# A change to a kernel

A Trainium2 kernel in Tile for eight cores. Each change is traced through the code before it is run; then its result is given, and at the end why.

## The inputs

From the reference program:

~~~python
D_MODEL = 2048
BATCH = 1
SEQ = 256
DEPTH = 1
SG_GROUPS = 8
SG_GROUP_DIM = 128
SG_WIDTH = SG_GROUPS * SG_GROUP_DIM
SG_CHUNK = 128
N_HEADS = 8
N_KV_HEADS = 2
HEAD_DIM = 128
Q_PER_KV = N_HEADS // N_KV_HEADS
Q_WIDTH = N_HEADS * HEAD_DIM
KV_WIDTH = N_KV_HEADS * HEAD_DIM
WINDOW = 128
BLOCK = 128
ROPE_THETA = 500000.0
ROT_DIM = HEAD_DIM // 4
N_BRANCHES = 2
D_FF = 5632
CONV_WIDTH = 3
EPS = 1e-6
MASK_VALUE = -1e30
IN_WIDTH = 2 * SG_WIDTH + Q_WIDTH + 2 * KV_WIDTH + N_BRANCHES * D_MODEL
kernel_name = "hybrid_sgmlp_swa_sink_convffn_block"
_drawn_inputs = setup_float32
def setup_float32(seed: int = 0) -> dict:
    key = jax.random.key(0)
    ks = jax.random.split(key, 20)
    f32 = jnp.float32
    def nrm(k, shape, scale):
        return jax.random.normal(k, shape, f32) * scale
    def gain(k, n):
        return 1.0 + 0.05 * jax.random.normal(k, (DEPTH, n), f32)
    return {
        "x": nrm(ks[0], (BATCH, SEQ, D_MODEL), 1.0),
        "norm_mix_pre": gain(ks[1], D_MODEL),
        "w_in": nrm(ks[2], (DEPTH, D_MODEL, IN_WIDTH), D_MODEL ** -0.5),
        "sg_ln_g": gain(ks[3], SG_WIDTH),
        "sg_ln_b": nrm(ks[4], (DEPTH, SG_WIDTH), 0.02),
        "sg_w": nrm(ks[5], (DEPTH, SG_GROUPS, SG_CHUNK, SG_CHUNK), SG_CHUNK ** -0.5),
        "sg_b": 1.0 + nrm(ks[6], (DEPTH, SG_GROUPS, SG_CHUNK), 0.05),
        "attn_sink": nrm(ks[7], (DEPTH, N_HEADS), 1.0),
        "w_branch_a": nrm(ks[8], (DEPTH, SG_WIDTH, D_MODEL), SG_WIDTH ** -0.5),
        "w_branch_b": nrm(ks[9], (DEPTH, Q_WIDTH, D_MODEL), Q_WIDTH ** -0.5),
        "w_out": nrm(ks[10], (DEPTH, D_MODEL, D_MODEL), D_MODEL ** -0.5),
        "norm_mix_post": gain(ks[11], D_MODEL),
        "norm_ffn_pre": gain(ks[12], D_MODEL),
        "w_up": nrm(ks[13], (DEPTH, D_MODEL, 2 * D_FF), D_MODEL ** -0.5),
        "conv_w": nrm(ks[14], (DEPTH, CONV_WIDTH, 2 * D_FF), CONV_WIDTH ** -0.5),
        "conv_b": nrm(ks[15], (DEPTH, 2 * D_FF), 0.01),
        "w_down": nrm(ks[16], (DEPTH, D_FF, D_MODEL), D_FF ** -0.5),
        "norm_ffn_post": gain(ks[17], D_MODEL),
    }
def setup_float32(seed=0):
    import zlib
    import numpy as np
    out = dict(_drawn_inputs(seed))
    spreads = {}
    factors = {'sg_ln_b': 5.192, 'attn_sink': 42.656, 'conv_b': 6.996}
    for name, (base, spread) in spreads.items():
        noise = np.random.default_rng([zlib.crc32(name.encode()), seed]).standard_normal(out[name].shape)
        drawn = base * np.exp(spread * noise) if base else spread * noise
        out[name] = __import__('jax').numpy.asarray(drawn.astype(out[name].dtype))
    for name, factor in factors.items():
        out[name] = (out[name] * factor).astype(out[name].dtype)
    return out
def setup_inputs():
    return {k: jnp.asarray(v).astype(jnp.bfloat16) for k, v in setup_float32(0).items()}
~~~

## The kernel

This version passes the check below.

~~~python
import numpy as np
import ml_dtypes
from concourse import mybir
import concourse.bass as bass
ALL = ("core_a", "core_b", "hbm")
BF = mybir.dt.bfloat16
F32 = mybir.dt.float32
AF = mybir.ActivationFunctionType
OP = mybir.AluOpType
AX = mybir.AxisListType
ET = mybir.EngineType
P = 128
D = 2048
KD = 16
FF = 5632
FC = 704
EPS = 1e-6
def input_shard_spec():
    return {
        "sg_ln_g": (None, ALL),
        "sg_ln_b": (None, ALL),
        "sg_w": (None, ALL, None, None),
        "sg_b": (None, ALL, None),
        "attn_sink": (None, ALL),
        "w_branch_a": (None, None, ALL),
        "w_branch_b": (None, None, ALL),
        "w_out": (None, None, ALL),
        "norm_mix_post": (None, ALL),
        "w_down": (None, None, ALL),
        "norm_ffn_post": (None, ALL),
    }
def _tables():
    pos = np.arange(256, dtype=np.float32)
    inv = np.float32(500000.0) ** (-np.arange(0, 32, 2, dtype=np.float32) / np.float32(32))
    ang = pos[:, None] * inv[None, :].astype(np.float32)
    cos, sin = np.cos(ang), np.sin(ang)
    c = np.concatenate([cos, cos], 1)
    s = np.concatenate([-sin, sin], 1)
    rope = np.stack([c, s], 1).reshape(2, 128, 64).transpose(1, 0, 2).astype(np.float32)
    i = np.arange(128)
    m0 = np.where(i[None, :] > i[:, None], -1e30, 0.0)
    m1 = np.where(i[None, :] < i[:, None], -1e30, 0.0)
    cb = np.concatenate([np.eye(128), m0, m1, np.ones((128, 1))], 1).astype(ml_dtypes.bfloat16)
    cf = np.concatenate([np.eye(128), np.ones((128, 128)), rope.reshape(128, 128), np.full((128, 2), -0.5)], 1)
    return np.ascontiguousarray(cb), np.ascontiguousarray(cf.astype(np.float32))
def kernel(tc, ins, outs):
    nc = tc.nc
    V, A, G, T, S = nc.vector, nc.scalar, nc.gpsimd, nc.tensor, nc.sync
    ds = bass.ds
    cb_np, cf_np = _tables()
    cb_d = nc.inline_tensor(cb_np, name="const_b")
    cf_d = nc.inline_tensor(cf_np, name="const_f")
    w_in, w_up = ins["w_in"], ins["w_up"]
    x_d = ins["x"][0]
    with (
        tc.sbuf_pool(name="sb", bufs=1) as sb,
        tc.psum_pool(name="ps", bufs=8) as psp,
        nc.allow_non_contiguous_dma(reason="column slices"),
    ):
        def st(shape, dt, name, tag=None):
            return sb.tile(shape, dt, name=name, tag=tag or name)
        def bank(shape, dt=F32, name="bank"):
            return psp.tile(shape, dt, name=name, tag="bank")
        xt = [st([P, 2, D], BF, "xt")][0]
        x_r = x_d.rearrange("(t p) d -> p t d", p=P)
        cb = st([P, 385], BF, "cb")
        cf = st([P, 386], F32, "cf")
        S.dma_start(out=cb[:], in_=cb_d[:, :])
        for c, eng in ((0, S), (1, A), (2, S), (3, A)):
            eng.dma_start(out=xt[:, :, c * 512:(c + 1) * 512], in_=x_r[:, :, c * 512:(c + 1) * 512])
        ident, mask0, mask1, ones1 = cb[:, 0:128], cb[:, 128:256], cb[:, 256:384], cb[:, 384:385]
        identf, onesf, rope, mhalf = cf[:, 0:128], cf[:, 128:256], cf[:, 256:384].rearrange("p (t c) -> p t c", t=2), cf[:, 384:386]
        va = st([32, P], BF, "va")
        G.dma_start(out=va[0:16, :], in_=ins["norm_mix_pre"][0].rearrange("(r c) -> r c", c=P))
        G.dma_start(out=va[16:32, :], in_=ins["norm_ffn_pre"][0].rearrange("(r c) -> r c", c=P))
        A.dma_start(out=cf[:], in_=cf_d[:, :])
        ps_ = S.partition_id()
        pg = G.partition_id()
        pv = V.partition_id()
        wtm = [st([P, 8, 320], BF, f"wtm{j}") for j in range(2)]
        wu = st([P, KD, P], BF, "wu")
        wg = [st([P, KD, 256], BF, f"wg{b}") for b in range(2)]
        win_r = w_in[0].rearrange("(k p) c -> p k c", p=P)
        for j in range(2):
            ks = slice(j * 8, j * 8 + 8)
            S.dma_start(out=wtm[j][:, :, 0:128], in_=win_r[:, ks, ds(ps_ * 128 + 1024, 128)])
            S.dma_start(out=wtm[j][:, :, 128:256], in_=win_r[:, ks, ds(ps_ * 128 + 2048, 128)])
            S.dma_start(out=wtm[j][:, :, 256:320], in_=win_r[:, ks, ds(ps_ * 64 + 3072, 64)])
        S.dma_start(out=wu[:], in_=win_r[:, :, ds(ps_ * 128, 128)])
        for b in range(2):
            S.dma_start(out=wg[b][:], in_=win_r[:, :, ds(ps_ * 256 + (3584 + 2048 * b), 256)])
        wbr = [st([P, 8, 256], BF, f"wbr{b}") for b in range(2)]
        S.dma_start(out=wbr[0][:], in_=ins["w_branch_a"][0].rearrange("(k p) c -> p k c", p=P))
        S.dma_start(out=wbr[1][:], in_=ins["w_branch_b"][0].rearrange("(k p) c -> p k c", p=P))
        wo = st([P, KD, 256], BF, "wo")
        S.dma_start(out=wo[:], in_=ins["w_out"][0].rearrange("(k p) c -> p k c", p=P))
        lng = st([P, 2, P], BF, "lng")
        G.dma_start(out=lng[:, 0, :], in_=ins["sg_ln_g"][0:1, :].partition_broadcast(P))
        G.dma_start(out=lng[:, 1, :], in_=ins["sg_ln_b"][0:1, :].partition_broadcast(P))
        sgw = st([P, P], BF, "sgw")
        G.dma_start(out=sgw[:], in_=ins["sg_w"][0, 0])
        sgb = st([1, P], BF, "sgb")
        G.dma_start(out=sgb[:], in_=ins["sg_b"][0])
        sinkb = st([P, 1], BF, "sinkb")
        G.dma_start(out=sinkb[:], in_=ins["attn_sink"][0:1, 0:1].partition_broadcast(P))
        g3b = st([P, 256], BF, "g3b")
        G.dma_start(out=g3b[:], in_=ins["norm_ffn_post"][0:1, :].partition_broadcast(P))
        vb = st([48, P], BF, "vb")
        G.dma_start(out=vb[0:2, :], in_=ins["norm_mix_post"][0].rearrange("(r c) -> r c", c=P))
        G.dma_start(out=vb[2:4, :], in_=ins["norm_ffn_pre"][0, ds(pg * 256, 256)].rearrange("(r c) -> r c", c=P))
        for gv_, off in ((0, 0), (1, FF)):
            for j in range(3):
                o = 4 + (gv_ * 4 + j) * 5
                G.dma_start(out=vb[o:o + 5, :], in_=ins["conv_w"][0, j, ds(pg * FC + off, 640)].rearrange("(r c) -> r c", c=P))
                G.dma_start(out=vb[44 + j:45 + j, gv_ * 64:gv_ * 64 + 64], in_=ins["conv_w"][0, j:j + 1, ds(pg * FC + (off + 640), 64)])
            o = 4 + (gv_ * 4 + 3) * 5
            G.dma_start(out=vb[o:o + 5, :], in_=ins["conv_b"][0, ds(pg * FC + off, 640)].rearrange("(r c) -> r c", c=P))
            G.dma_start(out=vb[47:48, gv_ * 64:gv_ * 64 + 64], in_=ins["conv_b"][0:1, ds(pg * FC + (off + 640), 64)])
        rc = st([P, 8, 2, 34], F32, "rc")
        aTa = st([P, 8, 256], BF, "aTa")
        bTa = [st([P, 8, P], BF, f"bTa{h}") for h in range(2)]
        ma = [st([P, 8, 2, P], BF, f"ma{h}") for h in range(2)]
        ya = [st([P, 8, 2, P], BF, f"ya{h}") for h in range(2)]
        sa = [st([P, 8, 4], F32, f"sa{h}") for h in range(2)]
        flat = "p r t c -> p r (t c)"
        acta = [st([P, 8, 256], BF, f"acta{i}") for i in range(3)]
        own = [t[:] for t in acta]
        acta = own + [ma[0][:].rearrange(flat), ma[1][:].rearrange(flat), aTa[:]]
        fsa = [st([P, 8, 1], F32, f"fsa{h}") for h in range(2)]
        oa = [ya[h][:].rearrange(flat) for h in range(2)]
        shared = [rc[:], aTa[:], *[t[:] for t in bTa + ma + ya + sa + fsa], *own]
        with tc.collective(replica_groups=[list(range(8))], shared_outs=shared, sems=28) as cc:
            sems = iter(cc.sems)
            def ag(dst, src, pat="R p f -> S p R f"):
                sem = next(sems)
                inc = cc.remote_dma_broadcast_einops(dst, src, remote_sem=sem, repeat=pat)
                cc.wait_inc(sem, inc, acquire=[dst])
            body(nc, tc, cc, ag, st, bank, locals(), ins, outs)
def body(nc, tc, cc, ag, st, bank, L, ins, outs):
    V, A, G, T, S = nc.vector, nc.scalar, nc.gpsimd, nc.tensor, nc.sync
    ds = bass.ds
    xt, cb, va, vb, wtm, wu, wg, wbr, wo = (L[k] for k in ("xt", "cb", "va", "vb", "wtm", "wu", "wg", "wbr", "wo"))
    ident, mask0, mask1, ones1, identf, onesf, rope, mhalf = (
        L[k] for k in ("ident", "mask0", "mask1", "ones1", "identf", "onesf", "rope", "mhalf"))
    lng, sgw, sgb, sinkb, g3b, pv = (L[k] for k in ("lng", "sgw", "sgb", "sinkb", "g3b", "pv"))
    rc, aTa, bTa, ma, ya, sa, acta, fsa, oa = (L[k] for k in ("rc", "aTa", "bTa", "ma", "ya", "sa", "acta", "fsa", "oa"))
    def rsq(out, in_):
        G.tensor_tensor(out, in_, mhalf[:, 0:in_.shape[1]], OP.pow)
    gps = bank([P, 32], BF)
    T.transpose(gps[:], va[:], ident[0:32, 0:32])
    gc = st([P, 32], F32, "gc")
    V.tensor_copy(gc[:], gps[:])
    g0c, g2c = gc[:, 0:16], gc[:, 16:32]
    hT = st([P, KD, 256], BF, "hT")
    xTr = st([P, KD, 256], BF, "xTr")
    for q in range(4):
        xp = bank([P, 4, 256], BF)
        for k in range(4):
            for t in range(2):
                kk = q * 4 + k
                T.transpose(xp[:, k, t * 128:(t + 1) * 128], xt[:, t, kk * 128:(kk + 1) * 128], ident)
        if q % 2 == 0:
            V.tensor_tensor(hT[:, q * 4:q * 4 + 4, :], xp[:], g0c[:, q * 4:q * 4 + 4].unsqueeze(2).to_broadcast([P, 4, 256]), OP.mult)
            A.copy(xTr[:, q * 4:q * 4 + 4, :], xp[:])
        else:
            for k in range(4):
                A.mul(hT[:, q * 4 + k, :], xp[:, k, :], g0c[:, q * 4 + k:q * 4 + k + 1])
            V.tensor_copy(xTr[:, q * 4:q * 4 + 4, :], xp[:])
    sx = st([P, 2], F32, "sx")
    jk = [st([P, 2, 2, 256], F32, "jka"), st([P, 2, 2, 256], F32, "jkb")]
    junk = st([P, 256], BF, "junk")
    A.activation(jk[0][:].bitcast(BF), xt[:, 0, :], AF.Square, accum_out=sx[:, 0:1])
    V.scalar_tensor_tensor(jk[1][:].bitcast(BF), xt[:, 1, :], 1.0, xt[:, 1, :], OP.mult, OP.mult, accum_out=sx[:, 1:2])
    mx = st([P, 2], F32, "mx")
    V.tensor_scalar(mx[:], sx[:], 1.0 / D, EPS, OP.mult, OP.add)
    rx = st([P, 2], F32, "rx")
    rsq(rx[:], mx[:])
    xo = st([P, 2, 256], BF, "xo")
    V.tensor_copy(xo[:], xt[:, :, ds(pv * 256, 256)])
    wup_r = ins['w_up'][0].rearrange("(k p) c -> p k c", p=P)
    wupg = [st([P, KD, 384], BF, "wupg0"), st([P, KD, 256], BF, "wupg1", "xt")]
    wupv = [st([P, KD, 384], BF, "wupv0"), st([P, KD, 256], BF, "wupv1")]
    wmix = st([P, KD, P], BF, "wmix")
    S.dma_start(out=wupg[0][:], in_=wup_r[:, :, ds(L['ps_'] * FC, 384)])
    S.dma_start(out=wupv[0][:], in_=wup_r[:, :, ds(L['ps_'] * FC + FF, 384)])
    S.dma_start(out=wupg[1][:], in_=wup_r[:, :, ds(L['ps_'] * FC + 384, 256)])
    S.dma_start(out=wupv[1][:], in_=wup_r[:, :, ds(L['ps_'] * FC + (FF + 384), 256)])
    S.dma_start(out=wmix[:, :, 0:64], in_=wup_r[:, :, ds(L['ps_'] * FC + 640, 64)])
    S.dma_start(out=wmix[:, :, 64:128], in_=wup_r[:, :, ds(L['ps_'] * FC + (FF + 640), 64)])
    tm = [bank([P, 320]) for _ in range(2)]
    for k in range(KD):
        for t in range(2):
            T.matmul(tm[t][:], hT[:, k, t * 128:(t + 1) * 128], wtm[k // 8][:, k % 8, :], start=(k == 0), stop=(k == KD - 1))
    gv = st([P, 2, P], F32, "gv")
    kvs = st([P, 2, 34], F32, "kvs")
    kvb = kvs[:].bitcast(BF)
    qs = st([P, 2, P], F32, "qs")
    for t in range(2):
        A.activation(gv[:, t, :], tm[t][:, 0:128], AF.Gelu_apprx_tanh, scale=rx[:, t:t + 1], accum_out=kvs[:, t, 32:33])
        A.activation(junk[:, 0:128], gv[:, t, :], AF.Square, accum_out=kvs[:, t, 33:34])
        V.tensor_scalar(kvb[:, t, 0:64], tm[t][:, 256:320], rx[:, t:t + 1], None, OP.mult)
    ag(rc[:], kvs[:], "R p t f -> S p R t f")
    for t in range(2):
        V.tensor_scalar(qs[:, t, :], tm[t][:, 128:256], rx[:, t:t + 1], None, OP.mult)
    def rowbc(dst_ps, r_col, name):
        dg = st([P, P], F32, name)
        V.tensor_scalar(dg[:], identf, r_col, None, OP.mult)
        T.matmul(dst_ps, onesf, dg[:], start=True, stop=True)
    rbp = bank([P, 2, P])
    for t in range(2):
        rowbc(rbp[:, t, :], rx[:, t:t + 1], f"dgx{t}")
    rbc = st([P, 256], F32, "rbc")
    V.tensor_copy(rbc[:], rbp[:].rearrange("p t c -> p (t c)"))
    def rope_apply(src, dst, name):
        t1 = st([P, 2, 32], F32, name + "1")
        t2 = st([P, 2, 32], F32, name + "2")
        V.tensor_tensor(t1[:], src[:, :, 0:32], rope[:, :, 0:32], OP.mult)
        V.tensor_tensor(t2[:, :, 0:16], src[:, :, 16:32], rope[:, :, 32:48], OP.mult)
        V.tensor_tensor(t2[:, :, 16:32], src[:, :, 0:16], rope[:, :, 48:64], OP.mult)
        V.tensor_tensor(dst[:, :, 0:32], t1[:], t2[:], OP.add)
        V.tensor_copy(dst[:, :, 32:128], src[:, :, 32:128])
    def tr2(src, name):
        pt = bank([P, 2, P], BF)
        for t in range(2):
            T.transpose(pt[:, t, :], src[:, t, :], ident)
        o = st([P, 256], BF, name)
        V.tensor_copy(o[:], pt[:].rearrange("p t c -> p (t c)"))
        return o
    pu = bank([P, 256])
    for k in range(KD):
        T.matmul(pu[:], L["wu"][:, k, :], hT[:, k, :], start=(k == 0), stop=(k == KD - 1))
    zu = st([P, 256], F32, "zu")
    V.tensor_tensor(zu[:], pu[:], rbc[:], OP.mult)
    uT = st([P, 256], BF, "uT")
    A.activation(uT[:], zu[:], AF.Gelu_apprx_tanh)
    qb = st([P, 2, P], BF, "qb")
    rope_apply(qs, qb, "rq")
    qT = tr2(qb, "qT")
    wTp = bank([P, P], BF)
    T.transpose(wTp[:], sgw[:], ident)
    wT = st([P, P], BF, "wT")
    V.tensor_copy(wT[:], wTp[:])
    sinkf = st([P, 2], F32, "sinkf")
    V.tensor_copy(sinkf[:, 0:1], sinkb[:])
    V.tensor_scalar(sinkf[:, 1:2], sinkb[:], -1.0, None, OP.mult)
    rcb = rc[:].bitcast(BF)
    ln = st([P, 2, 2], F32, "ln")
    V.tensor_reduce(ln[:], rc[:, :, :, 32:34].rearrange("p r t s -> p t s r"), AX.X, OP.add)
    V.tensor_scalar(ln[:], ln[:], 1.0 / 1024, None, OP.mult)
    mu2 = st([P, 2], F32, "mu2")
    V.tensor_tensor(mu2[:], ln[:, :, 0], ln[:, :, 0], OP.mult)
    var = st([P, 2], F32, "var")
    V.scalar_tensor_tensor(var[:], ln[:, :, 1], EPS, mu2[:], OP.add, OP.subtract)
    rl = st([P, 2], F32, "rl")
    rsq(rl[:], var[:])
    kq = st([P, 2, P], BF, "kq")
    hb = (pv // 4) * 2
    hv = hb + 4
    kr = st([P, 2, 2, 64], BF, "kr")
    V.tensor_copy(kr[:].rearrange("p t r c -> p r t c"), rcb[:, ds(hb, 2), :, 0:64])
    rope_apply(kr[:].rearrange("p t r c -> p t (r c)"), kq, "rk")
    kT = tr2(kq, "kT")
    vv = st([P, 2, 2, 64], BF, "vv")
    V.tensor_copy(vv[:].rearrange("p t r c -> p r t c"), rcb[:, ds(hv, 2), :, 0:64])
    SC = float(128 ** -0.5)
    bT = [st([P, P], BF, f"bT{h}") for h in range(2)]
    for h in range(2):
        sp = bank([P, 256])
        T.matmul(sp[:], qT[:, h * 128:(h + 1) * 128], kT[:], start=True, stop=False)
        T.matmul(sp[:, (1 - h) * 128:(2 - h) * 128], ident, mask0 if h == 0 else mask1, start=False, stop=True)
        rm = st([P, 1], F32, f"rm{h}")
        V.reduce_max(rm[:], sp[:], AX.X)
        nm = st([P, 1], F32, f"nm{h}")
        V.tensor_scalar(nm[:], rm[:], -SC, sinkf[:, 1:2], OP.mult, OP.min)
        pr = st([P, 256], BF, f"pr{h}")
        dn = st([P, 2], F32, f"dn{h}")
        A.activation(pr[:], sp[:], AF.Exp, bias=nm[:], scale=SC, accum_out=dn[:, 0:1])
        A.activation(dn[:, 1:2], sinkf[:, 0:1], AF.Exp, bias=nm[:])
        rd = st([P, 1], F32, f"rd{h}")
        V.tensor_tensor(rd[:], dn[:, 0:1], dn[:, 1:2], OP.add)
        V.reciprocal(rd[:], rd[:])
        V.tensor_scalar(pr[:], pr[:], rd[:], None, OP.mult)
        pT = bank([P, 2, P], BF)
        for kt in range(2):
            T.transpose(pT[:, kt, :], pr[:, kt * 128:(kt + 1) * 128], ident)
        pTs = st([P, 2, P], BF, f"pTs{h}")
        V.tensor_copy(pTs[:], pT[:])
        bp = bank([P, P])
        for kt in range(2):
            T.matmul(bp[:], vv[:, kt].rearrange("p r c -> p (r c)"), pTs[:, kt, :], start=(kt == 0), stop=(kt == 1))
        A.copy(bT[h][:], bp[:])
        ag(bTa[h][:], bT[h][:])
    aT = st([P, 256], BF, "aT")
    vz = bank([P, 2, P])
    onr = st([1, P], BF, "onr")
    V.memset(onr[:], 1.0)
    for t in range(2):
        vn = st([P, P], BF, f"vn{t}")
        V.tensor_scalar(vn[:], gv[:, t, :], ln[:, t, 0:1], rl[:, t:t + 1], OP.subtract, OP.mult)
        V.tensor_tensor(vn[:], vn[:], lng[:, 0, :], OP.mult)
        V.tensor_tensor(vn[:], vn[:], lng[:, 1, :], OP.add)
        T.matmul(vz[:, t, :], vn[:], wT[:], start=True, stop=False)
        T.matmul(vz[:, t, :], onr[:], sgb[:], start=False, stop=True)
    V.tensor_tensor(aT[:], vz[:].rearrange("p t c -> p (t c)"), uT[:], OP.mult)
    ag(aTa[:], aT[:])
    th = []
    zgt = st([P, 2, 2, 256], F32, "zgt", "jkb")
    gbt = st([P, 4, 2, P], F32, "gbt", "jka")
    for b in range(2):
        pg_ = bank([P, 2, 256])
        for dt in range(2):
            for k in range(KD):
                T.matmul(pg_[:, dt, :], wg[b][:, k, dt * 128:(dt + 1) * 128], hT[:, k, :], start=(k == 0), stop=(k == KD - 1))
        zg = zgt[:, b]
        V.tensor_tensor(zg[:], pg_[:], rbc[:].unsqueeze(1).to_broadcast([P, 2, 256]), OP.mult)
        th_ = st([P, 2, 256], BF, f"th{b}")
        A.activation(th_[:], zg[:], AF.Tanh, scale=0.5)
        th.append(th_)
    wdt = [st([P, 3, 5, 256], BF, "wd0", "wg0"), st([P, 3, 5, 256], BF, "wd1", "wg1"), st([P, 2, 5, 256], BF, "wd2", "wtm0")]
    wdh = st([P, 8, 256], BF, "wdh", "wu")
    for r in range(8):
        S.dma_start(out=wdt[r // 3][:, r % 3], in_=ins["w_down"][0, r * FC:r * FC + 640, :].rearrange("(i p) c -> p i c", p=P))
    S.dma_start(out=wdh[64:128], in_=ins["w_down"][0].rearrange("(r q) c -> q r c", q=FC)[640:704])
    vps = bank([P, 48], BF)
    T.transpose(vps[:], vb[:], ident[0:48, 0:48])
    vc = st([P, 48], F32, "vc")
    V.tensor_copy(vc[:], vps[:])
    g1o, g2o = vc[:, 0:2], vc[:, 2:4]
    g12 = st([P, 2], F32, "g12")
    V.tensor_tensor(g12[:], g1o, g2o, OP.mult)
    xg1 = st([P, 2, 256], BF, "xg1")
    V.tensor_tensor(xg1[:], xTr[:, ds(pv * 2, 2), :], g1o.unsqueeze(2).to_broadcast([P, 2, 256]), OP.mult)
    xg2 = xTr
    for k in range(KD):
        V.tensor_scalar(xg2[:, k, :], xTr[:, k, :], g2c[:, k:k + 1], None, OP.mult)
    for h in range(2):
        hs = slice(h * 128, (h + 1) * 128)
        pb = []
        for b in range(2):
            p_ = bank([P, 2, P])
            for dt in range(2):
                for r in range(8):
                    rhs = aTa[:, r, hs] if b == 0 else bTa[h][:, r, :]
                    T.matmul(p_[:, dt, :], wbr[b][:, r, dt * 128:(dt + 1) * 128], rhs, start=(r == 0), stop=(r == 7))
            s_ = gbt[:, 2 * h + b]
            V.scalar_tensor_tensor(s_[:], th[b][:, :, hs], 1.0, p_[:], OP.add, OP.mult)
            pb.append(s_)
        m = st([P, 2, P], BF, f"m{h}")
        V.tensor_tensor(m[:], pb[0][:], pb[1][:], OP.add)
        ag(ma[h][:], m[:], "R p t f -> S p R t f")
    yg1 = []
    for h in range(2):
        hs = slice(h * 128, (h + 1) * 128)
        yp = bank([P, 2, P])
        for dt in range(2):
            for k in range(KD):
                T.matmul(yp[:, dt, :], wo[:, k, dt * 128:(dt + 1) * 128], ma[h][:, k // 2, k % 2, :], start=(k == 0), stop=(k == KD - 1))
        y2 = st([P, 2, P], BF, f"y2{h}")
        for dt in range(2):
            V.tensor_scalar(y2[:, dt, :], yp[:, dt, :], g12[:, dt:dt + 1], None, OP.mult)
        ag(ya[h][:], y2[:], "R p t f -> S p R t f")
        q1 = st([P, 2, P], BF, f"q1{h}")
        A.activation(q1[:], yp[:], AF.Square)
        q2 = st([P, 2, P], BF, f"q2{h}")
        V.tensor_tensor(q2[:], yp[:], xg1[:, :, hs], OP.mult)
        q3 = st([P, 2, P], BF, f"q3{h}")
        y1 = st([P, 2, P], BF, f"y1{h}")
        for dt in range(2):
            A.activation(q3[:, dt, :], yp[:, dt, :], AF.Square, scale=g1o[:, dt:dt + 1])
        for dt in range(2):
            A.mul(y1[:, dt, :], yp[:, dt, :], g1o[:, dt:dt + 1])
        yg1.append(y1)
        spq = bank([P, 4])
        for i, q in enumerate((q1, q2, q3)):
            for dt in range(2):
                T.matmul(spq[:, i:i + 1], q[:, dt, :], ones1, start=(dt == 0), stop=(dt == 1))
        ss = st([P, 4], F32, f"ss{h}")
        V.memset(ss[:, 3:4], 0.0)
        V.tensor_copy(ss[:, 0:3], spq[:, 0:3])
        ag(sa[h][:], ss[:])
    up = [st([P, 2, 258], BF, f"up{i}") for i in range(5)] + [st([P, 1, 258], BF, "up5")]
    for i in range(6):
        G.memset(up[i][:, :, 0:1], 0.0)
        G.memset(up[i][:, :, 257:258], 0.0)
    mvt = st([P, 2, KD, P], BF, "mvt", "hT")
    mv = [mvt[:, 0], mvt[:, 1]]
    r1s = []
    def wrow(gv_, j, i):
        if i == 5:
            return vc[:, 44 + j:45 + j]
        o = 4 + (gv_ * 4 + j) * 5 + i
        return vc[:, o:o + 1]
    for h in range(2):
        hs = slice(h * 128, (h + 1) * 128)
        sr = st([P, 4], F32, f"sr{h}")
        V.tensor_reduce(sr[:], sa[h][:].rearrange("p r s -> p s r"), AX.X, OP.add)
        m1 = st([P, 1], F32, f"m1{h}")
        V.tensor_scalar(m1[:], sr[:, 0:1], 1.0 / D, 4 * EPS, OP.mult, OP.add)
        r1 = st([P, 1], F32, f"r1{h}")
        rsq(r1[:], m1[:])
        r1s.append(r1)
        rp1 = bank([P, P])
        rowbc(rp1[:], r1[:], f"dg1{h}")
        r1b = st([P, P], BF, f"r1b{h}")
        V.tensor_copy(r1b[:], rp1[:])
        yv = ya[h][:].rearrange("p r t c -> p (r t) c")
        for c in range(4):
            cs = slice(c * 4, c * 4 + 4)
            V.tensor_tensor(mv[h][:, cs, :], yv[:, cs, :], r1b[:].unsqueeze(1).to_broadcast([P, 4, P]), OP.mult)
            V.tensor_tensor(mv[h][:, cs, :], mv[h][:, cs, :], xg2[:, cs, hs], OP.add)
        e1 = st([P, 1], F32, f"e1{h}")
        V.tensor_scalar(e1[:], sr[:, 2:3], r1[:], None, OP.mult)
        V.scalar_tensor_tensor(e1[:], sr[:, 1:2], 2.0, e1[:], OP.mult, OP.add)
        V.scalar_tensor_tensor(e1[:], e1[:], r1[:], sx[:, h:h + 1], OP.mult, OP.add)
        V.tensor_scalar(e1[:], e1[:], 1.0 / D, EPS, OP.mult, OP.add)
        r2 = st([P, 1], F32, f"r2{h}")
        rsq(r2[:], e1[:])
        rp2 = bank([P, P])
        rowbc(rp2[:], r2[:], f"dg2{h}")
        r2b = st([P, P], F32, f"r2b{h}")
        V.tensor_copy(r2b[:], rp2[:])
        lo, n = (0, 127) if h == 0 else (127, 129)
        for i in range(6):
            nt = 2 if i < 5 else 1
            pu_ = bank([P, 2, P])
            for gv_ in range(nt):
                for k in range(KD):
                    if i == 5:
                        w = wmix[:, k, :]
                    else:
                        w = (wupg, wupv)[gv_][i // 3][:, k, (i % 3) * 128:(i % 3) * 128 + 128]
                    T.matmul(pu_[:, gv_, :], w, mv[h][:, k, :], start=(k == 0), stop=(k == KD - 1))
            V.tensor_tensor(up[i][:, :, 1 + h * 128:129 + h * 128], pu_[:, 0:nt, :], r2b[:].unsqueeze(1).to_broadcast([P, nt, P]), OP.mult)
            cv = []
            for gv_ in range(nt):
                u_ = up[i][:, gv_, :]
                c0 = st([P, 129], BF, f"c{h}{i}{gv_}", f"c{i}{gv_}")
                o = 47 if i == 5 else 4 + (gv_ * 4 + 3) * 5 + i
                A.activation(c0[:, 0:n], u_[:, lo + 1:lo + 1 + n], AF.Identity, bias=vc[:, o:o + 1], scale=wrow(gv_, 1, i))
                V.scalar_tensor_tensor(c0[:, 0:n], u_[:, lo:lo + n], wrow(gv_, 0, i), c0[:, 0:n], OP.mult, OP.add)
                V.scalar_tensor_tensor(c0[:, 0:n], u_[:, lo + 2:lo + 2 + n], wrow(gv_, 2, i), c0[:, 0:n], OP.mult, OP.add)
                cv.append(c0)
            gl = st([P, 129], BF, f"gl{h}{i}", f"gl{i}")
            ac = st([P, 129], BF, f"ac{h}{i}")
            if i < 5:
                A.activation(gl[:, 0:n], cv[0][:, 0:n], AF.Gelu_apprx_tanh)
                V.tensor_tensor(ac[:, 0:n], gl[:, 0:n], cv[1][:, 0:n], OP.mult)
            else:
                A.activation(gl[64:128, 0:n], cv[0][0:64, 0:n], AF.Gelu_apprx_tanh)
                V.tensor_tensor(ac[64:128, 0:n], gl[64:128, 0:n], cv[0][64:128, 0:n], OP.mult)
            q = slice(0, 128) if i < 5 else slice(64, 128)
            ag(acta[i][q, :, lo:lo + n], ac[q, 0:n])
    for h in range(2):
        hs = slice(h * 128, (h + 1) * 128)
        fp = bank([P, 256])
        first = True
        for i in range(5):
            for r in range(8):
                T.matmul(fp[:], acta[i][:, r, hs], wdt[r // 3][:, r % 3, i, :], start=first, stop=False)
                first = False
        for r in range(8):
            T.matmul(fp[:], acta[5][64:128, r, hs], wdh[64:128, r, :], start=False, stop=(r == 7))
        fs = st([P, 1], F32, f"fs{h}")
        A.activation(junk[:, 0:256], fp[:], AF.Square, accum_out=fs[:])
        ag(fsa[h][:], fs[:])
        fg = st([P, 256], F32, f"fg{h}")
        V.tensor_tensor(fg[:], fp[:], g3b[:], OP.mult)
        xp2 = bank([P, 2, P], BF)
        for dt in range(2):
            T.transpose(xp2[:, dt, :], yg1[h][:, dt, :], ident)
        x2 = st([P, 256], F32, f"x2{h}")
        V.scalar_tensor_tensor(x2[:], xp2[:].rearrange("p t c -> p (t c)"), r1s[h][:], xo[:, h, :], OP.mult, OP.add)
        f1 = st([P, 1], F32, f"f1{h}")
        V.tensor_reduce(f1[:], fsa[h][:].rearrange("p r s -> p s r"), AX.X, OP.add)
        V.tensor_scalar(f1[:], f1[:], 1.0 / D, EPS, OP.mult, OP.add)
        r3 = st([P, 1], F32, f"r3{h}")
        rsq(r3[:], f1[:])
        ob = st([P, 256], BF, f"ob{h}")
        V.scalar_tensor_tensor(ob[:], fg[:], r3[:], x2[:], OP.mult, OP.add)
        ag(oa[h], ob[:])
        S.dma_start(out=outs[0][0, hs, :], in_=oa[h].rearrange("p r c -> p (r c)"))
~~~

## The check

Each version is built for the chip and then run in the instruction-level simulator with its race detector on. The run must end, and the outputs must be finite and agree with the reference within bounds. A version can fail by a data race, a semaphore race, a deadlock, NaN or inf, wrong values, a read of memory that it has not written, or a refusal by the build. The simulator fills memory that was never written with NaN and refuses most reads of bytes that still belong to an earlier tile. Tile gives a tile its slot at its first write; tiles of one tag take their slots in the order in which the code first writes them, while other ready work may be reordered; a deadlock over slots is found when the kernel is built.

## Change 1, to the kernel above

~~~diff
--- before.py
+++ after.py
@@ -77,45 +77,51 @@
         ps_ = S.partition_id()
         pg = G.partition_id()
         pv = V.partition_id()
-        wtm = [st([P, 8, 320], BF, f"wtm{j}") for j in range(2)]
+        lng = st([P, 2, P], BF, "lng")
+        sgw = st([P, P], BF, "sgw")
+        sgb = st([1, P], BF, "sgb")
+        sinkb = st([P, 1], BF, "sinkb")
+        g3b = st([P, 256], BF, "g3b")
+        G.dma_start(out=sgw[:], in_=ins["sg_w"][0, 0])
+        G.dma_start(out=lng[:, 0, :], in_=ins["sg_ln_g"][0:1, :].partition_broadcast(P))
+        G.dma_start(out=lng[:, 1, :], in_=ins["sg_ln_b"][0:1, :].partition_broadcast(P))
+        A.dma_start(out=sgb[:], in_=ins["sg_b"][0])
+        A.dma_start(out=sinkb[:], in_=ins["attn_sink"][0:1, 0:1].partition_broadcast(P))
+        wtm = [st([P, 4, 320], BF, f"wtm{j}") for j in range(4)]
         wu = st([P, KD, P], BF, "wu")
         wg = [st([P, KD, 256], BF, f"wg{b}") for b in range(2)]
         win_r = w_in[0].rearrange("(k p) c -> p k c", p=P)
-        for j in range(2):
-            ks = slice(j * 8, j * 8 + 8)
+        for j in range(4):
+            ks = slice(j * 4, j * 4 + 4)
             S.dma_start(out=wtm[j][:, :, 0:128], in_=win_r[:, ks, ds(ps_ * 128 + 1024, 128)])
             S.dma_start(out=wtm[j][:, :, 128:256], in_=win_r[:, ks, ds(ps_ * 128 + 2048, 128)])
             S.dma_start(out=wtm[j][:, :, 256:320], in_=win_r[:, ks, ds(ps_ * 64 + 3072, 64)])
-        S.dma_start(out=wu[:], in_=win_r[:, :, ds(ps_ * 128, 128)])
+        for j in range(4):
+            ks = slice(j * 4, j * 4 + 4)
+            S.dma_start(out=wu[:, ks, :], in_=win_r[:, ks, ds(ps_ * 128, 128)])
         for b in range(2):
-            S.dma_start(out=wg[b][:], in_=win_r[:, :, ds(ps_ * 256 + (3584 + 2048 * b), 256)])
+            for j in range(4):
+                ks = slice(j * 4, j * 4 + 4)
+                S.dma_start(out=wg[b][:, ks, :], in_=win_r[:, ks, ds(ps_ * 256 + (3584 + 2048 * b), 256)])
         wbr = [st([P, 8, 256], BF, f"wbr{b}") for b in range(2)]
-        S.dma_start(out=wbr[0][:], in_=ins["w_branch_a"][0].rearrange("(k p) c -> p k c", p=P))
-        S.dma_start(out=wbr[1][:], in_=ins["w_branch_b"][0].rearrange("(k p) c -> p k c", p=P))
+        for b, n in enumerate(("w_branch_a", "w_branch_b")):
+            for j in range(2):
+                ks = slice(j * 4, j * 4 + 4)
+                S.dma_start(out=wbr[b][:, ks, :], in_=ins[n][0].rearrange("(k p) c -> p k c", p=P)[:, ks, :])
+        vb = st([48, P], BF, "vb")
+        S.dma_start(out=vb[0:2, :], in_=ins["norm_mix_post"][0].rearrange("(r c) -> r c", c=P))
+        S.dma_start(out=vb[2:4, :], in_=ins["norm_ffn_pre"][0, ds(ps_ * 256, 256)].rearrange("(r c) -> r c", c=P))
+        for gv_, off in ((0, 0), (1, FF)):
+            o = 4 + gv_ * 20
+            S.dma_start(out=vb[o:o + 15, :].rearrange("(j r) c -> j r c", j=3), in_=ins["conv_w"][0, :, ds(ps_ * FC + off, 640)].rearrange("j (r c) -> j r c", c=P))
+            S.dma_start(out=vb[44:47, gv_ * 64:gv_ * 64 + 64], in_=ins["conv_w"][0, :, ds(ps_ * FC + (off + 640), 64)])
+            S.dma_start(out=vb[o + 15:o + 20, :], in_=ins["conv_b"][0, ds(ps_ * FC + off, 640)].rearrange("(r c) -> r c", c=P))
+            S.dma_start(out=vb[47:48, gv_ * 64:gv_ * 64 + 64], in_=ins["conv_b"][0:1, ds(ps_ * FC + (off + 640), 64)])
+        S.dma_start(out=g3b[:], in_=ins["norm_ffn_post"][0:1, :].partition_broadcast(P))
         wo = st([P, KD, 256], BF, "wo")
-        S.dma_start(out=wo[:], in_=ins["w_out"][0].rearrange("(k p) c -> p k c", p=P))
-        lng = st([P, 2, P], BF, "lng")
-        G.dma_start(out=lng[:, 0, :], in_=ins["sg_ln_g"][0:1, :].partition_broadcast(P))
-        G.dma_start(out=lng[:, 1, :], in_=ins["sg_ln_b"][0:1, :].partition_broadcast(P))
-        sgw = st([P, P], BF, "sgw")
-        G.dma_start(out=sgw[:], in_=ins["sg_w"][0, 0])
-        sgb = st([1, P], BF, "sgb")
-        G.dma_start(out=sgb[:], in_=ins["sg_b"][0])
-        sinkb = st([P, 1], BF, "sinkb")
-        G.dma_start(out=sinkb[:], in_=ins["attn_sink"][0:1, 0:1].partition_broadcast(P))
-        g3b = st([P, 256], BF, "g3b")
-        G.dma_start(out=g3b[:], in_=ins["norm_ffn_post"][0:1, :].partition_broadcast(P))
-        vb = st([48, P], BF, "vb")
-        G.dma_start(out=vb[0:2, :], in_=ins["norm_mix_post"][0].rearrange("(r c) -> r c", c=P))
-        G.dma_start(out=vb[2:4, :], in_=ins["norm_ffn_pre"][0, ds(pg * 256, 256)].rearrange("(r c) -> r c", c=P))
-        for gv_, off in ((0, 0), (1, FF)):
-            for j in range(3):
-                o = 4 + (gv_ * 4 + j) * 5
-                G.dma_start(out=vb[o:o + 5, :], in_=ins["conv_w"][0, j, ds(pg * FC + off, 640)].rearrange("(r c) -> r c", c=P))
-                G.dma_start(out=vb[44 + j:45 + j, gv_ * 64:gv_ * 64 + 64], in_=ins["conv_w"][0, j:j + 1, ds(pg * FC + (off + 640), 64)])
-            o = 4 + (gv_ * 4 + 3) * 5
-            G.dma_start(out=vb[o:o + 5, :], in_=ins["conv_b"][0, ds(pg * FC + off, 640)].rearrange("(r c) -> r c", c=P))
-            G.dma_start(out=vb[47:48, gv_ * 64:gv_ * 64 + 64], in_=ins["conv_b"][0:1, ds(pg * FC + (off + 640), 64)])
+        for j in range(4):
+            ks = slice(j * 4, j * 4 + 4)
+            S.dma_start(out=wo[:, ks, :], in_=ins["w_out"][0].rearrange("(k p) c -> p k c", p=P)[:, ks, :])
         rc = st([P, 8, 2, 34], F32, "rc")
         aTa = st([P, 8, 256], BF, "aTa")
         bTa = [st([P, 8, P], BF, f"bTa{h}") for h in range(2)]
@@ -178,19 +184,22 @@
     xo = st([P, 2, 256], BF, "xo")
     V.tensor_copy(xo[:], xt[:, :, ds(pv * 256, 256)])
     wup_r = ins['w_up'][0].rearrange("(k p) c -> p k c", p=P)
-    wupg = [st([P, KD, 384], BF, "wupg0"), st([P, KD, 256], BF, "wupg1", "xt")]
-    wupv = [st([P, KD, 384], BF, "wupv0"), st([P, KD, 256], BF, "wupv1")]
-    wmix = st([P, KD, P], BF, "wmix")
-    S.dma_start(out=wupg[0][:], in_=wup_r[:, :, ds(L['ps_'] * FC, 384)])
-    S.dma_start(out=wupv[0][:], in_=wup_r[:, :, ds(L['ps_'] * FC + FF, 384)])
-    S.dma_start(out=wupg[1][:], in_=wup_r[:, :, ds(L['ps_'] * FC + 384, 256)])
-    S.dma_start(out=wupv[1][:], in_=wup_r[:, :, ds(L['ps_'] * FC + (FF + 384), 256)])
-    S.dma_start(out=wmix[:, :, 0:64], in_=wup_r[:, :, ds(L['ps_'] * FC + 640, 64)])
-    S.dma_start(out=wmix[:, :, 64:128], in_=wup_r[:, :, ds(L['ps_'] * FC + (FF + 640), 64)])
+    wup0 = st([P, KD, 2, 384], BF, "wup0")
+    wup1 = [st([P, 6, 2, 320], BF, "wup1a", "xt"), st([P, 10, 2, 320], BF, "wup1b")]
+    def wup1s(k, g_, c):
+        return wup1[0][:, k, g_, c] if k < 6 else wup1[1][:, k - 6, g_, c]
+    for j in range(4):
+        ks = slice(j * 4, j * 4 + 4)
+        for g_ in range(2):
+            S.dma_start(out=wup0[:, ks, g_, :], in_=wup_r[:, ks, ds(L['ps_'] * FC + g_ * FF, 384)])
+    for k0, n in ((0, 3), (3, 3), (6, 3), (9, 3), (12, 4)):
+        for g_ in range(2):
+            t_, o_ = (wup1[0], k0) if k0 < 6 else (wup1[1], k0 - 6)
+            S.dma_start(out=t_[:, o_:o_ + n, g_, :], in_=wup_r[:, k0:k0 + n, ds(L['ps_'] * FC + (384 + g_ * FF), 320)])
     tm = [bank([P, 320]) for _ in range(2)]
     for k in range(KD):
         for t in range(2):
-            T.matmul(tm[t][:], hT[:, k, t * 128:(t + 1) * 128], wtm[k // 8][:, k % 8, :], start=(k == 0), stop=(k == KD - 1))
+            T.matmul(tm[t][:], hT[:, k, t * 128:(t + 1) * 128], wtm[k // 4][:, k % 4, :], start=(k == 0), stop=(k == KD - 1))
     gv = st([P, 2, P], F32, "gv")
     kvs = st([P, 2, 34], F32, "kvs")
     kvb = kvs[:].bitcast(BF)
@@ -316,10 +325,11 @@
         th_ = st([P, 2, 256], BF, f"th{b}")
         A.activation(th_[:], zg[:], AF.Tanh, scale=0.5)
         th.append(th_)
-    wdt = [st([P, 3, 5, 256], BF, "wd0", "wg0"), st([P, 3, 5, 256], BF, "wd1", "wg1"), st([P, 2, 5, 256], BF, "wd2", "wtm0")]
+    wdt = [st([P, 3, 5, 256], BF, "wd0", "wg0"), st([P, 3, 5, 256], BF, "wd1", "wg1"), st([P, 1, 5, 256], BF, "wd2", "wtm0"), st([P, 1, 5, 256], BF, "wd3", "wtm1")]
     wdh = st([P, 8, 256], BF, "wdh", "wu")
+    wds = [wdt[0][:, 0], wdt[0][:, 1], wdt[0][:, 2], wdt[1][:, 0], wdt[1][:, 1], wdt[1][:, 2], wdt[2][:, 0], wdt[3][:, 0]]
     for r in range(8):
-        S.dma_start(out=wdt[r // 3][:, r % 3], in_=ins["w_down"][0, r * FC:r * FC + 640, :].rearrange("(i p) c -> p i c", p=P))
+        S.dma_start(out=wds[r], in_=ins["w_down"][0, r * FC:r * FC + 640, :].rearrange("(i p) c -> p i c", p=P))
     S.dma_start(out=wdh[64:128], in_=ins["w_down"][0].rearrange("(r q) c -> q r c", q=FC)[640:704])
     vps = bank([P, 48], BF)
     T.transpose(vps[:], vb[:], ident[0:48, 0:48])
@@ -421,14 +431,21 @@
         V.tensor_copy(r2b[:], rp2[:])
         lo, n = (0, 127) if h == 0 else (127, 129)
         for i in range(6):
+            if h == 0 and i == 5:
+                wmix = st([P, KD, P], BF, "wmix", "wbr0")
+                for g_ in range(2):
+                    V.tensor_copy(wmix[:, 0:6, g_ * 64:g_ * 64 + 64], wup1[0][:, :, g_, 256:320])
+                    V.tensor_copy(wmix[:, 6:16, g_ * 64:g_ * 64 + 64], wup1[1][:, :, g_, 256:320])
             nt = 2 if i < 5 else 1
             pu_ = bank([P, 2, P])
             for gv_ in range(nt):
                 for k in range(KD):
                     if i == 5:
                         w = wmix[:, k, :]
+                    elif i < 3:
+                        w = wup0[:, k, gv_, i * 128:i * 128 + 128]
                     else:
-                        w = (wupg, wupv)[gv_][i // 3][:, k, (i % 3) * 128:(i % 3) * 128 + 128]
+                        w = wup1s(k, gv_, slice((i - 3) * 128, (i - 2) * 128))
                     T.matmul(pu_[:, gv_, :], w, mv[h][:, k, :], start=(k == 0), stop=(k == KD - 1))
             V.tensor_tensor(up[i][:, :, 1 + h * 128:129 + h * 128], pu_[:, 0:nt, :], r2b[:].unsqueeze(1).to_broadcast([P, nt, P]), OP.mult)
             cv = []
@@ -456,7 +473,7 @@
         first = True
         for i in range(5):
             for r in range(8):
-                T.matmul(fp[:], acta[i][:, r, hs], wdt[r // 3][:, r % 3, i, :], start=first, stop=False)
+                T.matmul(fp[:], acta[i][:, r, hs], wds[r][:, i, :], start=first, stop=False)
                 first = False
         for r in range(8):
             T.matmul(fp[:], acta[5][64:128, r, hs], wdh[64:128, r, :], start=False, stop=(r == 7))
~~~

### Trace

1. The diff, hunk by hunk.
- Loads: `lng`, `sgw` stay on G and move earlier. `sgb`, `sinkb` move to A. `wtm` becomes four [P,4,320] tiles, and `wu`, `wg`, `wbr`, `wo` load in k-slices. `vb` and `g3b` move from G to S, `vb` with merged `conv_w` loads.
- Up weights: `wupg`/`wupv` become `wup0` [P,16,2,384] and `wup1` (6 k-rows on tag "xt", 10 k-rows on a new tag). `wmix` loses its DMA.
- tm loop: index `wtm[k // 4][:, k % 4, :]`.
- Down weights: four `wdt` tiles on wg0, wg1, wtm0, wtm1, with the views `wds`.
- FFN loop: `wmix` on tag "wbr0", filled by V copies at h=0, i=5; new weight indices.
- Final loop: `wds[r][:, i, :]`.

2. `wtm`: j=0 loads k 0..3, j=1 loads 4..7, j=3 loads 12..15. The matmul at k=0 reads wtm[0] row 0, k=6 reads wtm[1] row 2, k=15 reads wtm[3] row 3. The columns 0:128, 128:256 and 256:320 are all written. The indices agree.

3. Slices of `wu`, `wg`, `wo`: j=0..3 cover 0:4, 4:8, 8:12, 12:16. `wbr` has k=8 and j=0,1 cover 0:4 and 4:8, each from its own `ins[n]`. No row is missed. The writes within a tile are disjoint, and Tile tracks each as an access that the later matmul needs.

4. `vb`: does every row have its earlier content? For gv_=0, o=4. The destination has 15 rows, 4..18, and source [3,640] becomes [3,5,128], so (j,r) goes to row 4+5j+r. The old row was 4+(0*4+j)*5+r, the same. conv_b goes to 19..23, formerly 4+15=19. For gv_=1, o=24: taps in 24..38, bias in 39..43. Rows 44..46 take taps 0..2 of the last 64 columns and row 47 the bias, in both halves. Rows 0..47 are all covered. The register moves from `pg` on G to `ps_` on S, matching the issuing engine. Source bounds at core 7: 4928+5632+640+64=11264, the full width.

5. Is the destination `vb[o:o + 15, :].rearrange("(j r) c -> j r c", j=3)` legal? Its pattern is [5 rows,3],[1 row,5],[1,128]: the second dim steps whole partitions. The Trainium skill's page on DMA warns that an SBUF-side pattern whose non-leading dim steps partitions builds but mis-addresses on the chip, since the partition comes from dim 0. Taken literally, r=1..4 would run past the 256-byte row, and rows 5..8 would stay unwritten. `T.transpose(vps[:], vb[:], ...)` would then read them.

6. Correction in scope to step 5. The page's example, `(k p) f -> p k f`, reorders partitions and cannot be one partition dim. Here the outer step is exactly five inner steps over five elements, so the walk is rows o..o+14 in plain order, equivalent to [1 row,15],[1,128]. If the DMA's lowering folds adjoining dims, or the simulator walks the flat pattern, the bytes land right. The code that lowers it is not printed, and the skill does not say whether such a pattern is folded. The risk stays open and is the largest of the change.

7. `wup0`: g_=0,1 take source column ps_*704 + g_*5632, 384 wide; i=0..2 read `wup0[:, k, gv_, i*128...]`, at most 384. `wup1`: (0,3),(3,3) fill rows 0..5 of the first tile; (6,3),(9,3),(12,4) fill rows 0..2, 3..5, 6..9 of the second. `wup1s` reads k=5 from row 5 of the first and k=15 from row 9 of the second. i=3 reads 0:128, i=4 reads 128:256, leaving 256:320 for `wmix`. Source end at core 7: 4928+384+5632+320=11264. In bounds.

8. `wup1a` on tag "xt": 6*2*320*2 = 7680 bytes, in xt's 8192. Its first write follows the transposes, the two squares and the `xo` copy in the code, all readers of xt. S waits for their release, and none needs a later S DMA. There is no cycle.

9. `wmix` on "wbr0": 4096 bytes against 4096. Every reader of `wbr[0]` lies in the branch loop for h=0,1, wholly before the FFN loop. The copies write 0:6 and 6:16 of k, and 0:64 and 64:128 of columns, from [P,6,64] and [P,10,64] sources: the full tile, bf16, SBUF to SBUF on V, all at partition 0. h=1 reuses the same Python name. Gate goes to columns 0..63 and value to 64..127, as the i=5 activations expect.

10. Down weights: `wds[6]` and `wds[7]` are [P,5,256], 2560 bytes each, on wtm0 and wtm1, whose slots hold 4*320*2=2560. Their old readers are the tm matmuls, earlier in the code. `wds[r][:, i, :]` is [P,256], and r=0..7 reach eight distinct views. This closes on the definition of `wds`.

11. Space: the old weights were 12288*2 + 8192 (wupv1) + 4096 (wmix), and the new are 24576 + 12800, a growth of 512. The per-partition sum of all tags: pre-body tiles 99020; body to xo 26264; wup 37376; up to bT 10816; softmax 2088; aT to vn 1280; th 2048; vc to xg1 1224; mix and y tiles 6176; up 5676; h-loop statistics about 3650; c, gl, ac 7482; tail about 5144. The total is about 208244, against about 208 KiB. Rounding each small tile to 32 bytes adds about 2000, to about 210300. It fits, with a thin margin.

12. Other moved loads: `sgb` and `sinkb` on A and `g3b` on S are plain bf16 copies or broadcasts without cast, legal on hardware queues by the skill's DMA page. `lng` and `sgw` keep their writers and names, and all are written before body reads them. No `ag` is added or removed, so `sems=28` is still met by the same count.

13. Weighing: slots, indices, tags and waits all close. The riskiest access is the split destination of the `conv_w` load; its rows run in unbroken order, `o + 5j + r`, which favours right placement in the simulator, while the literal hardware warning would leave rows of `vb` unwritten. The forecast is a pass, with that access as the main doubt.

Verdict before the run: it passes the check (chance of passing: 58 in 100).

### Result

The version read memory that it had not written, or went out of bounds.

~~~text
concourse.bass_interp.WorkerFailure: Worker process crashed during simulation: 1 (exit code 1), 2 (exit code 1), 3 (exit code 1), 4 (exit code 1), 5 (exit code 1), 6 (exit code 1), 7 (exit code 1), 8 (exit code 1)
Worker 1 raised ValueError: vb_165: access pattern [[640, 3], [1, 640]] at element offset 512, with 2-byte elements, spans bytes [0, 1280) of each partition, counted from the tensor's first byte there, but the tensor's bytes there are [0, 256). On trn2 a run past the end does not wrap into the next partition: it lands on whatever is allocated after the tensor in the same one. Keep the access inside the tensor, or allocate one tensor that covers the whole range
(The other workers' errors are in this exception's `raised`, and on stderr.)
~~~

## Trying a fix

Step 5 found it. The destination `vb[o:o + 15, :].rearrange("(j r) c -> j r c", j=3)` became [[640, 3], [1, 640]]: three partitions and 640 elements along each. Offset 512 is row 4, and 1280 bytes overrun the 256 of a `vb` row. One DMA per tap keeps five rows as dim 0.

~~~diff
--- before.py
+++ after.py
@@ -114,5 +114,6 @@
         for gv_, off in ((0, 0), (1, FF)):
             o = 4 + gv_ * 20
-            S.dma_start(out=vb[o:o + 15, :].rearrange("(j r) c -> j r c", j=3), in_=ins["conv_w"][0, :, ds(ps_ * FC + off, 640)].rearrange("j (r c) -> j r c", c=P))
+            for j in range(3):
+                S.dma_start(out=vb[o + j * 5:o + j * 5 + 5, :], in_=ins["conv_w"][0, j, ds(ps_ * FC + off, 640)].rearrange("(r c) -> r c", c=P))
             S.dma_start(out=vb[44:47, gv_ * 64:gv_ * 64 + 64], in_=ins["conv_w"][0, :, ds(ps_ * FC + (off + 640), 64)])
             S.dma_start(out=vb[o + 15:o + 20, :], in_=ins["conv_b"][0, ds(ps_ * FC + off, 640)].rearrange("(r c) -> r c", c=P))
~~~

Each tap now writes five whole rows from `o + j * 5`, the form of the passing kernel, so rows 4 to 18 and 24 to 38 are filled within 256 bytes. The merged load of rows 44 to 46 steps one partition per tap in dim 0 and stays. Four more DMAs need no new tile. What remains is whatever the first error hid. The space total and the slot order of `wup1a` and `wmix` close by count, so a pass is likely. Chance of passing: 82 in 100.

The patched version passed the check.

The run confirms that the overrun was the only fault this check stopped on: slots, space and order also passed; the patched version was not run on a chip. The patch cures the addressing, since each tap's five rows are dim 0 again. It gives up the merging of the 640-column `conv_w` loads, three DMAs instead of one for each `gv_`, but keeps them on S and keeps the merged `vb[44:47, ...]` load.

## Why change 1 failed

The rule is the one on DMA in the Trainium skill: only dim 0 of an SBUF-side pattern selects partitions, and a later dim that steps rows is applied inside the partition. On a chip the taps' r=1..4 would land in whatever follows `vb` (not run). Before the change each j had its own DMA to `vb[o:o + 5, :]`, with the rows as dim 0.

The trace in hindsight. Step 5 reached the cause. Step 6 weakened it with "equivalent to [1 row,15],[1,128]", which would hold only if the two row dims were folded or walked flat; it left that open. The rule speaks of any non-leading dim that steps whole partitions; contiguous row order gives no exemption. Printed code settles it: `j=3` leaves r as dim 1 with a step of exactly one row of `vb`.

Step 4's "(j,r) goes to row 4+5j+r" and "Rows 0..47 are all covered" fail for the same reason: of rows 4..18, the merged load addresses only partitions 4, 9 and 14, and of rows 24..38 only 24, 29 and 34. Step 13 then set the simulator's likely leniency against the page's warning. The growth of 512 and the sum 208244 in step 11 hold as arithmetic, and the patched version fits.

To carry over. When several SBUF DMAs are merged through a rearranged destination, check that only dim 0 of that pattern steps partitions; a later dim that steps one row mis-addresses even if the rows run in unbroken order. The rule exempts only a destination walked through a DGE shape register.
